# A change to a kernel

A Trainium2 kernel in raw Bass. Each change is traced through the code before it is run; then its result is given, and at the end why.

## The inputs

From the reference program:

~~~python
D_MODEL = 1024
BATCH = 1
SEQ = 512
DEPTH = 2
HEAD_DIM = 64
SCALE = HEAD_DIM ** -0.5
ROPE_THETA = 10000.0
NORM_EPS = 1e-5
BAND = 128
A_HEADS = 8
A_KV_HEADS = 2
A_GROUP = A_HEADS // A_KV_HEADS
CMP_BLOCK = 32
CMP_STRIDE = 16
CMP_HIDDEN = 256
SEL_BLOCK = 64
SEL_TOPK = 16
NSA_WINDOW = 512
NSA_QBLOCK = 64
N_BRANCH = 3
B_HEADS = 8
B_KV_HEADS = 2
B_GROUP = B_HEADS // B_KV_HEADS
B_WINDOW = 128
C_HEADS = 16
C_PATTERNS = ((128, 1), (512, 4), (2048, 16))
A_Q = A_HEADS * HEAD_DIM
A_KV = A_KV_HEADS * HEAD_DIM
A_GATES = A_HEADS * N_BRANCH
B_Q = B_HEADS * HEAD_DIM
B_KV = B_KV_HEADS * HEAD_DIM
EVEN_IN = A_Q + 6 * A_KV + A_GATES + B_Q + 2 * B_KV
EVEN_MIX = A_Q + B_Q
ODD_IN = 3 * C_HEADS * HEAD_DIM
ODD_MIX = C_HEADS * HEAD_DIM
FFN_HIDDEN = -(-8 * D_MODEL // (3 * 256)) * 256
N_EVEN = (DEPTH + 1) // 2
N_ODD = DEPTH // 2
N_EVEN_2 = (DEPTH + 1) // 2
N_ODD_2 = DEPTH // 2
EPS = 1e-6
NEG_INF = -1e30
Q_BLOCK = 128
FOX_WIDTH = D_MODEL // 2
FOX_HEAD_DIM = 64
def setup_inputs(seed=0):
    out = dict(first_inputs(seed))
    for name, value in second_inputs(seed + 1).items():
        if name != "x":
            out[name + "_2"] = value
    return out
def setup_inputs(seed=0):
    import zlib
    import numpy as np
    out = dict(_drawn_inputs(seed))
    spreads = {}
    factors = {'attn_norm': 3.366,
     'cmp_pe_k': 8.0,
     'cmp_pe_v': 5.282,
     'sinks': 5.37,
     'g_mix_post_2': 2.758,
     'g_cross_pre_2': 3.58,
     'g_cross_post_2': 3.038,
     'g_ffn_pre_2': 2.822,
     'g_ffn_post_2': 4.235,
     'c_conv_b_2': 4.156,
     'c_b_a_2': 54.064,
     'c_b_i_2': 23.384}
    for name, (base, spread) in spreads.items():
        noise = np.random.default_rng([zlib.crc32(name.encode()), seed]).standard_normal(out[name].shape)
        drawn = base * np.exp(spread * noise) if base else spread * noise
        out[name] = __import__('jax').numpy.asarray(drawn.astype(out[name].dtype))
    for name, factor in factors.items():
        out[name] = (out[name] * factor).astype(out[name].dtype)
    return out
~~~

## The kernel

This version passes the check below. Parts that the changes do not touch are left out, as marked.

~~~python
from contextlib import ExitStack
import numpy as np
import concourse.bass as bass
from concourse import mybir
P = 128
D = 1024
KT = D // P
T = 512
TB = T // P
MEM = 256
MB = MEM // P
FF = 2816
FJ = FF // P
HD = 64
SCALE = HD ** -0.5
NC_CMP = T // 16 - 1
BLK = 64
CT = 8
CW = CT * P
RING = 4
# ... lines 21 to 47 left out
CMP_CHUNKS = 8
# ... lines 49 to 54 left out
def value_pieces(v):
    at, pieces = v * CW, []
    while at < (v + 1) * CW:
        k, a = divmod(at, V0_COLS)
        n = min(V0_COLS - a, (v + 1) * CW - at)
        pieces.append((k, slice(a, a + n), slice(at - v * CW, at - v * CW + n)))
# ... lines 61 to 75 left out
for _name, _n in [(f"g_{n}", KT) for n in GAINS] + [
        ("sink", 8), ("pe", 32), ("w2v", 128), ("w2k", 256), ("abconv", 12), ("cconv", 32),
        ("cbias", 8), ("ba", 8), ("bi", 8), ("lam", 8), ("bf", 1)]:
    SMALL[_name] = slice(_at, _at + _n)
# ... lines 80 to 83 left out
TOGETHER = {"ab_in": 3, "gu2": 3, "c_u": 3, "gu3": 3, "c_out": 3}
ROWS = ["final", "ab_in", "xo0", "gu2", "dn2", "c_u", "xo1", "gu3", "dn3"]
ADDS = {name: KT - 2 if name in ROWS else KT - 1 for name in SUMS}
class Seq:
# ... lines 88 to 94 left out
    def enter(self, i, first, per):
        self.i, self.per, self.base, self.before = i, per, first * per, self.n
# ... lines 97 to 102 left out
def two_stacks(nc, x_in, mem_in, weights, small_in, tables_in, rope_in, cmpmask_in, sel_dram, out):
# ... lines 104 to 106 left out
    with ctx:
# ... lines 108 to 113 left out
        w_hi = sb("w_hi", [P, RING, CW], f32r)
        w_lo = sb("w_lo", [P, RING, CW], f32r)
# ... lines 116 to 128 left out
        tmpb = sb("tmpb", [P, 2, T])
# ... lines 130 to 140 left out
        def place(name, shape, kib, dt=f32):
            if kib == 0:
                with nc.sbuf_tensor(name, shape, dt) as here:
                    return here
            with nc.sbuf_tensor(name + "_below", [P, int(kib * 256)], f32):
                with nc.sbuf_tensor(name, shape, dt) as here:
                    return here
# ... lines 148 to 174 left out
        q_f = place("q_f", [P, 4, T], 0)
        k_f = place("k_f", [P, 4, T], 8)
        v_tf = place("v_tf", [P, 4, TB, P], 24)
        gated = place("gated", [P, 4, 2 + T], 32)
        conv_f = place("conv_f", [P, 4, T], 41)
        cum = place("cum", [8, T], 57)
        cum_r = place("cum_r", [P, T], 49, f32r)
        sel_r = place("sel_r", [P, 4, P], 53, f32r)
        fw = place("fw", [8, 4, T], 59)
        sel = place("sel", [P, 4, P], 59)
# ... lines 185 to 192 stand in the diff
        i_l = place("i_l", [P, 8, T], 0)
        gate_r = place("gate_r", [P, 8, T], 0)
        y_l = place("y_l", [P, 8, T], 0, f32r)
        u_r = place("u_r", [P, 8, T], 16)
        y_h = place("y_h", [P, 8, T], 16, f32r)
        r_l = place("r_l", [P, 8, T], 32)
        u_h = place("u_h", [P, 8, T], 48, f32r)
        decay = place("decay", [P, 8, T], 48)
        u_l = place("u_l", [P, 8, T], 64, f32r)
        z_u = place("z_u", [P, 4, 3 + T], 80)
        ps = ctx.enter_context(nc.psum_tensor("ps", [P, 8, T], f32))
        S_BANKS, PT_BANKS, MISC = (0, 1, 2), (3, 6), 7
        NORMED_BANKS, RSTD_BANK = (4, 5), 6
        IDLE_BANK = 6
# ... lines 207 to 210 left out
        evac_done = sem("evac_done")
# ... lines 212 to 217 left out
        dve_self = sem("dve_self")
# ... lines 219 to 231 left out
        proj_ready = sem("proj_ready")
# ... lines 233 to 266 left out
        def seg(group, two, opens=True, closes=True):
            return dict(group=group, two=two, opens=opens, closes=closes, begins=False, ends=False, at=0)
        def step(*segs):
            at = 0
            for i, sg in enumerate(segs):
                nk, sunk = sg["two"][0]["nk"], sg["two"][0]["sink"] is not None
                first = at + (16 * i if sunk else 0)
                sg["at"], sg["weights"] = at, slice(first, first + nk)
                sg["sink_at"] = first - 1 if i else first + nk
                sg["exps"] = slice(first - (sunk and i > 0), first + nk + (sunk and i == 0))
# ... lines 277 to 280 left out
        def side_by_side(two):
            places = [(a, *place) for a, u in enumerate(two) for place in u["places"]]
            return [places] if places[0][1] != slice(0, P) else [[place] for place in places]
        def tokens(t):
            return slice(t * P, (t + 1) * P)
# ... lines 286 to 302 left out
        def steps_layer0():
            def pair(branch, t, j):
                first = max(0, t - 1) if branch == "B" else 0
                nk = (t + 1 - first) * P
# ... lines 307 to 309 left out
                for b, h in enumerate((j, j + 4)):
                    rows = slice(b * HD, (b + 1) * HD)
                    q = q_r0[rows, j + (4 if branch == "B" else 0), tokens(t)]
                    k = k_r0[rows, which, first * P:(t + 1) * P]
                    vals = [v_t0[:, which, kb, rows] for kb in range(first, t + 1)]
# ... lines 315 to 330 left out
            both = lambda segs: [step(*segs[i:i + 2]) for i in range(0, len(segs), 2)]
            m1, b0 = both(m1), both(b0)
            steps += [m1[0], b0[0], m1[1], m1[2], b0[1], m1[3]]
            return with_banks(steps + both(b1) + both(b2) + both(b3), (4, 5))
        def steps_causal(q, k, v, halves, scale, banks, forget=False):
            def group(t, half):
                g = new_group(t, half)
                segs = []
                for i in range(4):
                    two, j = [], 4 * half + i
                    for b in range(2):
                        rows = slice(b * HD, (b + 1) * HD)
# ... lines 343 to 356 left out
        def steps_memory(banks):
            def group(t, half):
                two = []
                for a in range(2):
                    h = 2 * half + a
                    qk = [(q_x[:, 2 * h + c, tokens(t)], k_x[:, 2 * h + c, :]) for c in range(2)]
                    places = [(slice(0, P), 2 * a + c,
                               [v_x[:, kb, h * 256 + c * P:h * 256 + (c + 1) * P] for kb in range(MB)])
                              for c in range(2)]
                    two.append(unit(qk, MEM, tab[:, 0:MEM], 1 / 16, places))
# ... lines 367 to 388 left out
        def _(sp):
            def load(c, slot, i=None):
                sp.dma_start(w_raw[:, slot, :],
                             weights[c] if i is None else
                             weights[bass.ds(c, 1)].rearrange("a p n -> p (a n)")).then_inc(w_in[slot], 16)
# ... lines 394 to 417 left out
        def _(pool):
            nc.gpsimd.memset(ones[:], 1.0).then_inc(pool_set, 1)
            def low(slot):
                nc.gpsimd.tensor_tensor(w_lo[:, slot], w_raw[:, slot], w_hi.bitcast(f32)[:, slot],
# ... lines 422 to 441 left out
            def sum_up(name):
                first = list(TOGETHER).index(name) * (KT - 1)
                before = sum(ADDS[n] for n in SUMS[:SUMS.index(name)])
                for m in range(1, KT - 1):
                    pool.wait_ge(sq_ready, first + m + 1)
                    if m > 1:
                        pool.wait_ge(acc_ready, before + m - 1)
                    nc.gpsimd.tensor_tensor(acc[:], acc[:], tmpa[:, m % 2], ALU.add).then_inc(acc_ready, 1)
# ... lines 450 to 483 left out
        def _(pe):
            xl_s, mixl, hl_s = Seq(), Seq(), Seq()
            accs, pairs_seen = Seq(), Seq()
            vtoks = Seq()
            mts, projs, rows_s = Seq(), Seq(), Seq()
            def keep_busy(n, bank):
                for _ in range(n):
                    nc.tensor.matmul(ps[:, bank, 0:2 * P], ones[:], rope[:, 0, 0:2 * P], start=True, stop=True)
            def product(dst, slot, tile, hi, lo, first, last):
                w = slice(tile * P, (tile + 1) * P)
# ... lines 494 to 500 stand in the diff
                    g = g0 + m
                    if i is not None:
                        pe.wait_ge(evac_done, i * RING + (g - 3))
                    elif g >= 4:
                        pe.wait_ge(evac_done, g - 3)
                    for k in range(n_k):
                        c = c0 + m * per_tile + k // CT
                        if k % CT == 0:
                            pe.wait_ge(lo_ready, chunk_at(c + 1, i, RING * per_tile))
                        if m == 0 and ready is not None and (i is None or after_first is None and name not in TOGETHER):
                            ready(k)
# ... lines 512 to 518 stand in the diff
                    pe.wait_ge(evac_done, g0 + n_m - 4)
                    pe.wait_ge(lo_ready, c0 + n_m)
                    for k in range(n_k):
                        ready(k)
                        for m in range(n_m):
                            hi, lo = rhs(m, k)
                            last = product(ps[:, (g0 + m) % 4, 0:n], (c0 + m) % RING, k, hi, lo,
                                           k == 0, k == n_k - 1)
                            if k == n_k - 1:
                                last.then_inc(chunk_done, 1)
                whole = tiles // RING
                first = 0
                together = TOGETHER.get(name, 1)
                if together > 1:
                    side_by_side_tiles(together)
                    for m in range(together, RING):
                        out_tile(m, None, (in_fourth or {1: row_sums, 3: broadcast_rows}) if m == together else {})
                    first = 1
                elif after_first is not None or not looped:
                    for m in range(RING if looped else tiles):
                        out_tile(m, None)
                        if m == 0 and after_first is not None:
                            after_first()
                    if not looped:
                        return
                    first = 1
                if whole - first == 1:
                    for m in range(first * RING, whole * RING):
                        out_tile(m, None)
                elif whole > first:
                    with pe.Fori(first, whole) as i:
# ... lines 550 to 555 left out
            def mix_tiles(hi, lo):
                return lambda m, k: (hi[:, k, :], lo[:, :, k, :])
            def x_tile_ready(k):
                pe.wait_ge(xl_ready, xl_s.next())
            def mix_tile_ready(n):
                def ready(k):
# ... lines 562 to 564 left out
                return ready
            def sum_squares(n=T):
# ... lines 567 to 570 left out
            def sum_squares_and_rows(n=T):
                sum_squares(n)
# ... lines 573 to 576 left out
            def value_tokens(name, steps):
                c0, n_v = CHUNK0[name] + TILES[name], V_CHUNKS[name]
                for v in range(n_v):
                    h, c, slot = v // 4, v % 4, (c0 + v) % RING
                    pe.wait_ge(lo_ready, c0 + v + 1)
                    for t in range(TB):
# ... lines 583 to 585 left out
                        for kk in range(2):
                            k, w = 2 * c + kk, slice(kk * T, (kk + 1) * T)
                            nc.tensor.matmul(bank, xh[:, k, tokens(t)], w_hi[:, slot, w], start=k == 0, stop=False)
                            nc.tensor.matmul(bank, xl[:, k, tokens(t)], w_hi[:, slot, w], start=False, stop=False)
                            last = nc.tensor.matmul(bank, xh[:, k, tokens(t)], w_lo[:, slot, w], start=False,
# ... lines 591 to 595 left out
                    if s == 0:
                        pe.wait_ge(proj_ready, projs.n)
# ... lines 598 to 622 left out
            def broadcast_rows():
                pe.wait_ge(rows_ready, rows_s.n)
                for t in range(TB):
                    last = nc.tensor.matmul(ps[:, MISC, tokens(t)], stat[:, 2, t:t + 1].broadcast_to([P, P]),
                                            ident[:], start=True, stop=True)
                last.then_inc(rstd_ready, 1)
            def scores(steps, s0, s):
# ... lines 630 to 633 left out
                for sg in steps[s]:
                    parts, cols = len(sg["two"][0]["qk"]), slice(sg["at"], sg["at"] + sg["two"][0]["nk"])
# ... lines 636 to 642 left out
            def attention(steps, hooks, last_of=None, begun=0):
                s0 = pairs_seen.n
                pairs_seen.n += len(steps)
                for s in range(begun, len(steps) + LAG):
# ... lines 647 to 650 left out
                    if TURN <= s < len(steps) + TURN:
                        for a in range(2):
# ... lines 653 to 656 left out
                            for sg in steps[s - TURN]:
                                for kb in range(sg["two"][a]["nk"] // P):
                                    first = sg["weights"].start + kb * P
                                    last = nc.tensor.transpose(ps[:, PT_BANKS[a], tokens(sg["at"] // P + kb)],
                                                               pr[:, n % 8, first:first + P], ident[:])
# ... lines 662 to 686 left out
            def compress(q):
# ... lines 688 to 692 left out
                dst = ps[0:BLK, 4 + kv, 0:256]
                for a in range(4):
                    k = 4 * (q % 4) + a
                    w = slice(a * 256, (a + 1) * 256)
                    nc.tensor.matmul(dst, blk_h[:, kv, k, :], w_hi[:, c % RING, w], start=k == 0, stop=False)
                    nc.tensor.matmul(dst, blk_l[:, kv, k, :], w_hi[:, c % RING, w], start=False, stop=False)
                    last = nc.tensor.matmul(dst, blk_h[:, kv, k, :], w_lo[:, c % RING, w],
# ... lines 700 to 721 left out
            for m in range(FIRST_TILES):
                pe.wait_ge(hi_ready, m + 1)
                for k in range(2):
                    if m == 0:
                        x_tile_ready(k)
                    hi, lo = x_tiles(m, k)
                    w = slice(k * P, (k + 1) * P)
                    nc.tensor.matmul(ps[:, BANK0["in_e"] + m, :], w_hi[:, m, w], hi, start=k == 0, stop=False)
                    nc.tensor.matmul(ps[:, BANK0["in_e"] + m, :], w_hi[:, m, w], lo, start=False, stop=False)
            for m in range(FIRST_TILES):
                pe.wait_ge(lo_ready, m + 1)
                for k in range(2):
                    w = slice(k * P, (k + 1) * P)
                    nc.tensor.matmul(ps[:, BANK0["in_e"] + m, :], w_lo[:, m, w], xh[:, k, :], start=False,
                                     stop=False)
            for k in range(2, KT):
                x_tile_ready(k)
                for m in range(FIRST_TILES):
                    last = product(ps[:, BANK0["in_e"] + m, :], m, k, *x_tiles(m, k), False, k == KT - 1)
# ... lines 741 to 744 left out
            for m in range(FIRST_TILES, TILES["in_e"]):
# ... lines 746 to 749 left out
                for k in range(KT):
                    last = product(ps[:, g % 4, :], c % RING, k, *x_tiles(m, k), k == 0, k == KT - 1)
# ... lines 752 to 792 left out
                    last = nc.tensor.matmul(ps[rows, g["bank"], tokens(j)], v_diag[:, a, j, :],
                                            pc_t[:, i % 2, a, :], start=False, stop=True)
                return last
            def first_values():
                c0 = in_e_chunk(TILES["in_e"] - 1) + 1
                pe.wait_ge(evac_done, TILES["in_e"] - 2)
                for v in range(V_CHUNKS["in_e"]):
                    slot = (c0 + v) % RING
                    pe.wait_ge(lo_ready, c0 + v + 1)
                    for t in range(TB):
                        if v == 0 and t == TB - 1:
                            pe.wait_ge(cmp_hid, 1)
                        for k, cols, w in value_pieces(v):
                            bank, xs = ps[:, 3 + t, cols], (slice(None), k, tokens(t))
                            nc.tensor.matmul(bank, xh[xs], w_hi[:, slot, w], start=k == 0, stop=False)
                            nc.tensor.matmul(bank, xl[xs], w_hi[:, slot, w], start=False, stop=False)
                            last = nc.tensor.matmul(bank, xh[xs], w_lo[:, slot, w], start=False, stop=k == KT - 1)
# ... lines 810 to 812 left out
                    if v == 0:
                        second_layer()
                        turn_gates()
                        pe.wait_ge(proj_ready, projs.n)
# ... lines 817 to 824 left out
            def feed_forward(f):
                linear(f"gu{f}", KT, x_tiles, ready=x_tile_ready, after_first=sum_squares)
# ... lines 827 to 829 left out
                linear(f"dn{f}", FJ, lambda m, k: (hh[:, k, :], hl[:, k, :]), ready=hidden_ready)
            linear("out_e", KT, mix_tiles(mix_h0, mix_l0), ready=mix_tile_ready(mts.n))
            feed_forward(0)
            linear("qkv", KT, x_tiles, ready=x_tile_ready, after_first=sum_squares_and_rows)
            projs.n += 16
            value_tokens("qkv", U1)
            attention(U1, {}, begun=BEGUN)
            linear("out_o", KT, mix_tiles(mix_h1, mix_l1), ready=mix_tile_ready(mts.n))
            feed_forward(1)
            norm_rows("ab_in", 5)
            def memory_attention(e):
                def kv_ready(k):
# ... lines 842 to 849 stand in the diff
                    pe.wait_ge(lo_ready, n + 1)
                    for t in range(MB):
                        g = BANK0[name] + TILES[name] + MB * (v // 4) + t
                        if c == 0:
                            pe.wait_ge(evac_done, g - 3)
                        for kk in range(2):
                            k, w = 2 * c + kk, slice(kk * T, (kk + 1) * T)
                            hi, lo = mem_h[:, k, tokens(t)], mem_l[:, k, tokens(t)]
                            nc.tensor.matmul(ps[:, g % 4, :], hi, w_hi[:, n % RING, w], start=k == 0, stop=False)
                            nc.tensor.matmul(ps[:, g % 4, :], lo, w_hi[:, n % RING, w], start=False, stop=False)
                            last = nc.tensor.matmul(ps[:, g % 4, :], hi, w_lo[:, n % RING, w], start=False,
                                                    stop=k == KT - 1)
                    last.then_inc(chunk_done, 1)
                linear(f"xq{e}", KT, x_tiles, ready=x_tile_ready, after_first=sum_squares)
                projs.n += 8
                pe.wait_ge(proj_ready, projs.n)
                attention(UX, {})
                linear(f"xo{e}", KT, x_tiles, ready=mix_tile_ready(mts.n))
                norm_rows(f"gu{2 + e}")
                linear(f"gu{2 + e}", KT, x_tiles, ready=x_tile_ready)
# ... lines 870 to 872 left out
                linear(f"dn{2 + e}", FJ, lambda m, k: (hh[:, k, :], hl[:, k, :]), ready=hidden_ready)
# ... lines 874 to 878 left out
            linear("ab_in", KT, x_tiles, ready=x_tile_ready)
# ... lines 880 to 890 left out
            linear("ab_out", KT, x_tiles, ready=ab_ready,
                   after_first=lambda: (keep_busy(6, IDLE_BANK), sum_squares_and_rows(MEM)))
            memory_attention(0)
            linear("c_u", KT, x_tiles, ready=x_tile_ready)
# ... lines 895 to 904 left out
            for kind, m in REC:
                c, g = REC_CHUNK[kind, m], REC_BANK[kind, m]
                pe.wait_ge(lo_ready, c + 1)
                if kind != "l":
                    rec_bank_free(g)
                    for k in range(KT):
                        last = product(ps[:, g % 4, :], c % RING, k, *x_tiles(m, k), k == 0, k == KT - 1)
                    last.then_inc(chunk_done, 1)
                    continue
                pe.wait_ge(proj_ready, projs.n + 2 * m + 2)
                for q in range(4):
                    rec_bank_free(g + q)
                    for k in range(2):
                        last = product(ps[:, (g + q) % 4, :], c % RING, 2 * q + k, u_h[:, 2 * m + k, :],
# ... lines 919 to 925 left out
            linear("c_out", KT, lambda m, k: (y_h[:, k, :], y_l[:, k, :]),
                   ready=states_ready,
                   in_fourth={0: lambda: sum_squares_and_rows(MEM)})
# ... lines 929 to 951 left out
        def _(act):
# ... lines 953 to 955 left out
            def high(c, i=None, per=0):
# ... lines 957 to 962 left out
                A(w_hi[:, s], w_raw[:, s], ACT.Copy).then_inc(hi_ready, 1)
# ... lines 964 to 993 left out
            def root(n=T):
                act.wait_ge(var_done, n_.var.next())
                A(tmpb[:, 0, 0:n], tmpb[:, 0, 0:n], ACT.Sqrt).then_inc(sd_done, 1)
# ... lines 997 to 1002 left out
            def swap_halves(dst, src, g):
                act.wait_ge(evac_done, g + 1)
                for a in (0, 64):
                    A(dst[a:a + 32], src[a + 32:a + 64], ACT.Copy)
                    last = A(dst[a + 32:a + 64], src[a:a + 32], ACT.Copy)
                last.then_inc(swap_ready, 1)
            def split_mix(g, hi, pairs):
                act.wait_ge(o_done, pairs)
                A(hi[:, 4 * g["half"]:4 * g["half"] + 4, tokens(g["t"])],
                  ps[:, g["bank"], :].rearrange("p (f q) -> p f q", f=4), ACT.Copy).then_inc(mixh_ready, 1)
            def exponential(steps, s0, s, a):
                n, slot = 2 * (s0 + s) + a, (s0 + s) % 4
                act.wait_ge(sm_done, n + 1)
                for i, sg in enumerate(steps[s]):
                    p = pr[:, n % 8, sg["exps"]]
                    last = A(p, p, ACT.Exp, scale=-1.0, bias=negm[:, slot, i, a:a + 1],
                             accum_out=den[:, slot, i, a:a + 1])
                last.then_inc(p_ready, 1)
            def value_tokens(name, dst, steps):
                c0, n_v = CHUNK0[name] + TILES[name], V_CHUNKS[name]
                for v in range(n_v):
# ... lines 1024 to 1030 left out
                    for t in range(TB):
# ... lines 1032 to 1035 left out
                        A(dst[:, v - 3:v + 1, t, :], ps[:, 4 + t, :].rearrange("p (j c) -> p j c", j=4), ACT.Copy,
                          scale=stat[:, 2, t:t + 1]).then_inc(vtok_copied, 1)
            def attention(steps, hooks, hi=xh, begun=0):
                s0 = n_.pairs.n
                n_.pairs.n += len(steps)
                for s in range(begun, len(steps) + LAG):
# ... lines 1042 to 1054 left out
                    for sg in steps[s - LAG] if s >= LAG else []:
                        if sg["ends"]:
                            split_mix(sg["group"], hi, s0 + s - LAG + 1)
                    for hook in hooks.get(s, []):
                        hook()
            def exp_neg_abs(dst, src):
                act.wait_ge(act_in, n_.act_in.next())
                A(dst, src, ACT.Exp, scale=-1.0).then_inc(act_out, 1)
            def gate_up(f):
                name = f"gu{f}"
                c0, g0 = CHUNK0[name], BANK0[name]
                def pair(j, i):
# ... lines 1067 to 1076 left out
                    dst = hh[:, j, :] if i is None else \
                        hh[:, bass.ds(i * 2 + j, 1), :].rearrange("p a t -> p (a t)")
                    A(dst, tmpb[:, j % 2], ACT.Copy).then_inc(hh_ready, 1)
# ... lines 1080 to 1092 left out
            def squares_out(name, y, n_k=1):
                for m in range(KT):
# ... lines 1095 to 1101 left out
                    else:
                        act.wait_ge(chunk_done, CHUNK0[name] + n_k * KT)
# ... lines 1104 to 1122 left out
            def block_half(kv, h, s):
                zv = z_c[h * HD:(h + 1) * HD, kv].rearrange("p (c r s) -> p r c s", r=8, s=2)
                dst = blk[s * HD:(s + 1) * HD]
# ... lines 1126 to 1237 left out
            def publish_memory(e):
                act.wait_ge(mem_in_sem, 16 * (e + 1))
                for m in range(KT):
                    square(mem[:, m], m, MEM)
                    A(mem_h[:, m], mem[:, m], ACT.Copy, scale=gain(f"mem{e}", m)).then_inc(mem_hi, 1)
# ... lines 1243 to 1303 left out
            def sigmoids(n, parts=range(4)):
                c, g = REC_CHUNK["l", n], REC_BANK["l", n]
                for q in parts:
# ... lines 1307 to 1310 left out
                    dst, bias = ((r_l, "ba"), (i_l, "bi"))[q // 2]
# ... lines 1312 to 1321 left out
            def decay_roots(k0):
                act.wait_ge(act_self, k0 // 4 + 1)
                act.wait_ge(proj_ready, PROJ_REC + 8)
# ... lines 1325 to 1356 left out
        def _(dve):
            n_ = Shared()
            V = nc.vector
            fp = lambda t: t.bitcast(f32)
            def mark(ins):
                ins.then_inc(dve_self, 1)
                return n_.dself.next()
            def link(ins):
                dve.wait_ge(dve_self, mark(ins))
            def accumulate(m, n=T):
# ... lines 1367 to 1370 left out
                V.tensor_tensor(acc[:, 0:n], acc[:, 0:n], tmpa[:, m % 2, 0:n], ALU.add).then_inc(acc_ready, 1)
# ... lines 1372 to 1379 left out
            def publish_from_bank(m, name):
                dve.wait_ge(xh_ready, n_.xh.next())
                if m:
                    if m > 1:
                        dve.wait_ge(acc_ready, n_.acc.n)
                    V.tensor_tensor(acc[:] if m == KT - 1 else ps[:, MISC, :], ps[:, MISC, :], tmpa[:, m % 2],
                                    ALU.add).then_inc(acc_ready, 1)
# ... lines 1387 to 1402 left out
            def inverse_rms(dst, eps, n=T):
                dve.wait_ge(ss_done, n_.ss.next())
                V.tensor_scalar(tmpb[:, 0, 0:n], ps[:, MISC, 0:n], 1.0 / D, eps, ALU.mult,
                                ALU.add).then_inc(var_done, 1)
                dve.wait_ge(sd_done, n_.sd.next())
                link(V.reciprocal(dst[:, 0:n], tmpb[:, 0, 0:n]))
            def inverse_rms_columns(eps, n=TB):
                dve.wait_ge(ss_done, n_.ss.next())
                V.tensor_scalar(stat[:, 1, 0:n], ps[:, IDLE_BANK, 0:n], 1.0 / D, eps, ALU.mult,
                                ALU.add).then_inc(var_done, 1)
                dve.wait_ge(sd_done, n_.sd.next())
                return V.reciprocal(stat[:, 2, 0:n], stat[:, 1, 0:n])
            def inverse_rms_rows(eps):
                dve.wait_ge(ss_done, n_.ss.next())
                V.tensor_scalar(stat[:, 1], ps[:, MISC, 0:TB], 1.0 / D, eps, ALU.mult, ALU.add).then_inc(var_done, 1)
# ... lines 1418 to 1427 left out
            def scaled(dst, bank, n=T, r=rstd, rows=P):
                return V.tensor_tensor(dst, bank[0:rows, 0:n], r[0:rows, 0:n], ALU.mult)
            def rotate(dst, src, swapped):
# ... lines 1431 to 1433 left out
                V.tensor_tensor(dst, dst, swapped, ALU.add).then_inc(proj_ready, 1)
# ... lines 1435 to 1448 left out
            def split_mix(g, hi, lo):
                dve.wait_ge(mixh_ready, n_.mixh.next())
                rows, t = slice(4 * g["half"], 4 * g["half"] + 4), g["t"]
                dst = xl[:, rows, tokens(t)] if lo is None else lo[:, t, rows, :]
                V.tensor_tensor(dst, ps[:, g["bank"], :].rearrange("p (f q) -> p f q", f=4),
                                fp(hi)[:, rows, tokens(t)], ALU.subtract).then_inc(mixl_ready, 1)
            def attention(steps, hooks, hi=xh, lo=None):
                s0 = n_.pairs.n
                n_.pairs.n += len(steps)
                for s in range(len(steps) + LAG):
                    slot = (s0 + s) % 4
# ... lines 1460 to 1491 left out
            def gate_up(f):
                name = f"gu{f}"
                c0, g0 = CHUNK0[name], BANK0[name]
                def pair(j, i):
                    for q, dst in ((0, tmpb), (1, tmpa)):
# ... lines 1497 to 1502 left out
                        scaled(dst[:, j % 2], ps[:, (g0 + m) % 4, :]).then_inc(evac_done, 1)
# ... lines 1504 to 1509 left out
                    V.tensor_tensor(at(hl), tmpb[:, j % 2], at(fp(hh)), ALU.subtract).then_inc(hl_ready, 1)
# ... lines 1511 to 1526 left out
            def residual(m, bank):
                return V.tensor_tensor(x[:, m], bank, x[:, m], ALU.add)
# ... lines 1529 to 1537 left out
            def decay_rates():
# ... lines 1539 to 1542 left out
                link(V.tensor_tensor(lp[:, 0], lp[:, 0], lp[:, 2], ALU.add))
                V.tensor_scalar(c4[:], lp[:, 0], 4.0, None, ALU.mult)
                link(V.tensor_scalar(c8[:], lp[:, 0], -8.0, None, ALU.mult))
            def first_low(m):
                dve.wait_ge(xh_ready, n_.xh.next())
                V.scalar_tensor_tensor(out=xl[:, m], in0=x[:, m], scalar=gain("attn0", m), in1=fp(xh)[:, m],
# ... lines 1549 to 1552 left out
            for c in range(FIRST_TILES):
                dve.wait_ge(hi_ready, c + 1)
                V.tensor_tensor(w_lo[:, c], w_raw[:, c], fp(w_hi)[:, c], ALU.subtract).then_inc(lo_ready, 1)
            for m in range(2, KT):
                first_low(m)
            for m in range(1, KT):
# ... lines 1559 to 1561 left out
                V.tensor_tensor(acc[:] if m == KT - 1 else ps[:, FIRST_SUM, :], ps[:, FIRST_SUM, :],
                                tmpa[:, m % 2], ALU.add).then_inc(acc_ready, 1)
# ... lines 1564 to 1566 left out
            for m in range(TILES["in_e"]):
# ... lines 1568 to 1576 left out
                dst = (z_c[:, m] if m < 2 else rot0[:, m % 2, 0] if m < 5
                       else q_p0[:, m - 5] if m < 9 else rot0[:, m % 2, 0] if m < 13 else gate_f[:])
                scaled(dst, bank).then_inc(evac_done, 1)
                if m == 0:
                    inverse_rms_columns(1e-5).then_inc(cols_ready, 1)
                if m in (2, 7):
# ... lines 1583 to 1585 left out
                    V.tensor_tensor(blk[:], blk[:], pe_cols.broadcast_to([P, 16, 62]),
                                    ALU.add).then_inc(blk_added, 1)
                if m in (3, 8):
                    kv = m // 8
                    dve.wait_ge(blk_hi, kv + 1)
                    V.tensor_tensor(blk_l[:, kv, :, 0:62], blk[:], fp(blk_h)[:, kv, :, 0:62], ALU.subtract).then_inc(cmp_blk, 1)
# ... lines 1592 to 1598 left out
                if 2 <= m < 13:
                    out_tile = k_r0[:, m - 2] if m < 5 else q_r0[:, m - 5]
                    pending = (out_tile, dst, rot0[:, m % 2, 1])
                else:
                    dve.wait_ge(evac_done, BANK0["in_e"] + m + 1)
                    V.engine_nop().then_inc(proj_ready, 1)
            dve.wait_ge(cmp_ps, 2)
            for g in range(2):
                rows = slice(g * HD, (g + 1) * HD)
# ... lines 1608 to 1613 left out
            def cmp_scores(i):
# ... lines 1615 to 1618 left out
                mask = cmask[:, t].rearrange("p (o c) -> p o c", o=1).broadcast_to([P, 4, 32])
                for g in range(2):
                    scores = ps[:, MISC, 0:256].rearrange("p (j g c) -> p g j c", j=4, g=2)[:, g]
                    last = V.tensor_tensor(s_c[:, i % 2, 4 * g:4 * g + 4], scores, mask, ALU.add)
# ... lines 1623 to 1625 left out
                V.tensor_tensor(s_c[:, i % 2], s_c[:, i % 2], cst[:, 0].rearrange("p (h o) -> p h o", o=1)
                                .broadcast_to([P, 8, 32]), ALU.subtract).then_inc(cmp_masked, 1)
            def cmp_weights(i):
                t = CMP_ORDER[i]
                dve.wait_ge(cmp_exped, i + 1)
                link(V.tensor_reduce(cst[:, 1], s_c[:, i % 2], AX.X, ALU.add))
# ... lines 1632 to 1635 left out
                V.tensor_tensor(s_c[:, i % 2], s_c[:, i % 2], cst[:, 1].rearrange("p (h o) -> p h o", o=1)
                                .broadcast_to([P, 8, 32]), ALU.mult).then_inc(cmp_norm, 1)
# ... lines 1638 to 1644 left out
            for m, bank in tiles("qkv"):
                if m == 0:
                    inverse_rms(rstd, 1e-5)
                scaled(rot1[:, m % 2, 0], bank).then_inc(evac_done, 1)
# ... lines 1649 to 1675 left out
            def add_normed(y, name, m):
# ... lines 1677 to 1680 left out
                x_updated(V.scalar_tensor_tensor(out=bank, in0=bank, scalar=gain(name, m),
                                                 in1=x[:, m], op0=ALU.mult, op1=ALU.add))
            def copies_out(name, y, n_k=1):
                for m in range(KT):
                    if m < KT - 1:
                        dve.wait_ge(chunk_done, CHUNK0[name] + n_k * (m + 1))
# ... lines 1687 to 1691 left out
            def add_normed_rows(y, name, gname=None):
                x0 = n_.x.n
                def normed(m):
                    if m >= 3:
                        dve.wait_ge(x_ready, x0 + m - 2)
                    return mark(V.tensor_tensor(ps[:, 4 + m % 3, :], y[:, m], ps[:, MISC, :], ALU.mult))
                def add(m, n):
                    dve.wait_ge(dve_self, n)
                    x_updated(V.scalar_tensor_tensor(out=x[:, m], in0=ps[:, 4 + m % 3, :], scalar=gain(name, m),
                                                     in1=x[:, m], op0=ALU.mult, op1=ALU.add))
                add(0, normed(0))
                n = normed(1)
                for m in range(1, KT):
                    after = normed(m + 1) if m < KT - 1 else None
                    add(m, n)
# ... lines 1707 to 1711 left out
            def normed_out(name):
                for m, bank in tiles(name):
                    if m == 0 and name in ("ab_out", "c_out"):
                        inverse_rms(rstd_m, 1e-6, MEM)
                    copy_out(y_mid)(m, bank).then_inc(evac_done, 1)
                    if m == 0 and name in ("ab_out", "c_out"):
                        link(inverse_rms_columns(1e-6, MB))
                    if m:
                        publish_square(m - 1)
                publish_square(KT - 1)
            def publish_memory(e):
                for m in range(KT):
# ... lines 1724 to 1730 stand in the diff
                    if m == 0:
                        inverse_rms(ps[:, RSTD_BANK, :], 1e-6)
                    scaled(k_x[:, m], bank, MEM, rstd_m).then_inc(evac_done, 1)
                    if m >= 2:
                        publish_from_bank(m - 2, f"cross_pre{e}")
                    add_normed(y_mid, f"mix_post{e}", m)
                    dve.wait_ge(evac_done, BANK0[f"xkv{e}"] + m + 1)
                    V.engine_nop().then_inc(proj_ready, 1)
                publish_from_bank(KT - 2, f"cross_pre{e}")
                publish_from_bank(KT - 1, f"cross_pre{e}")
                for h in range(2):
                    dve.wait_ge(chunk_done, CHUNK0[f"xkv{e}"] + TILES[f"xkv{e}"] + 4 * (h + 1))
                    for t in range(MB):
                        g = BANK0[f"xkv{e}"] + TILES[f"xkv{e}"] + MB * h + t
                        V.tensor_scalar(v_x[:, t, h * T:(h + 1) * T], ps[:, g % 4, :], stat[:, 2, t:t + 1], None,
                                        ALU.mult).then_inc(evac_done, 1)
                for m, bank in tiles(f"xq{e}"):
                    if m == 0:
                        inverse_rms(rstd, 1e-6)
                    scaled(q_x[:, m], bank).then_inc(evac_done, 1)
                    dve.wait_ge(evac_done, BANK0[f"xq{e}"] + m + 1)
                    V.engine_nop().then_inc(proj_ready, 1)
# ... lines 1753 to 1760 left out
            def forget_sums():
                link(V.tensor_scalar(fw[:, 0], fw[:, 0], small[0:8, SMALL["bf"]], None, ALU.add))
# ... lines 1763 to 1767 left out
                link(V.tensor_tensor_scan(out=cum[:], data0=fw[:, 0], data1=fw[:, 3], initial=0.0,
                                          op0=ALU.add, op1=ALU.add))
                V.engine_nop().then_inc(act_in, 1)
            for m, bank in tiles("ab_in"):
                if m == 0:
                    inverse_rms_kept(1e-6)
                    link(scaled(fw[:, 0], bank, rows=8))
                    V.engine_nop().then_inc(evac_done, 1)
                    V.memset(fp(cum_r)[:], 0.0)
                    V.memset(gated[:, :, 0:2], 0.0).then_inc(proj_ready, 1)
# ... lines 1778 to 1782 left out
                if m == 5:
                    dve.wait_ge(act_out, n_.act_out.next())
                    for b in range(2):
                        V.tensor_tensor(cum_r[b * HD + 32:b * HD + 40], cum[:], fp(cum_r)[0:8],
# ... lines 1787 to 1789 left out
                if kind in "qk":
                    scaled({"q": q_f, "k": k_f}[kind][:, j], bank).then_inc(evac_done, 1)
                elif kind == "c":
                    scaled(gated[:, j, 2:2 + T], bank).then_inc(evac_done, 1)
                else:
                    scaled(tmpb[:, m % 2], bank).then_inc(evac_done, 1)
                dve.wait_ge(evac_done, BANK0["ab_in"] + m + 1)
                w = lambda a: col("abconv", 3 * j + a)
                if kind == "u":
                    link(V.tensor_tensor(gated[:, j, 2:2 + T], gated[:, j, 2:2 + T], tmpb[:, m % 2], ALU.mult))
                    link(V.tensor_scalar(conv_f[:, j], gated[:, j, 2:2 + T], w(2), None, ALU.mult))
                    for a in (1, 0):
                        ins = V.scalar_tensor_tensor(out=conv_f[:, j], in0=gated[:, j, a:a + T], scalar=w(a),
                                                     in1=conv_f[:, j], op0=ALU.mult, op1=ALU.add)
                        if a:
                            link(ins)
                    ins.then_inc(proj_ready, 1)
                elif kind == "b":
                    dve.wait_ge(proj_ready, PROJ_AB + m)
                    V.tensor_tensor(conv_f[:, j], conv_f[:, j], tmpb[:, m % 2], ALU.mult).then_inc(feat_in, 1)
                    V.engine_nop().then_inc(proj_ready, 1)
                else:
                    V.engine_nop().then_inc(proj_ready, 1)
            def split_conv(j):
                dve.wait_ge(feat_hi, j + 1)
                V.tensor_tensor(xl[:, 4 + j], conv_f[:, j], fp(xh)[:, 4 + j], ALU.subtract).then_inc(feat_ready, 1)
# ... lines 1816 to 1824 left out
            def taken(what, dst):
                dve.wait_ge(chunk_done, REC_CHUNK[what] + 1)
                scaled(dst, ps[:, REC_BANK[what] % 4, :]).then_inc(evac_done, 1)
# ... lines 1828 to 1831 left out
            def conv(m):
# ... lines 1833 to 1835 left out
                link(V.tensor_scalar(u, z[:, 3:3 + T], w(3), col("cbias", m), ALU.mult, ALU.add))
                for a in (2, 1, 0):
                    ins = V.scalar_tensor_tensor(out=u, in0=z[:, a:a + T], scalar=w(a), in1=u,
                                                 op0=ALU.mult, op1=ALU.add)
# ... lines 1840 to 1842 left out
            def conv_low(m):
                dve.wait_ge(u_hi, m + 1)
                V.tensor_tensor(u_l[:, m], ps[:, 4 + m % 3, :], fp(u_h)[:, m], ALU.subtract).then_inc(proj_ready, 1)
            def inputs(n):
                for k in range(2 * n, 2 * n + 2):
                    dve.wait_ge(lru_sig, 2 * n + k + 3)
                    mark(V.tensor_tensor(u_r[:, k], u_r[:, k], i_l[:, k], ALU.mult))
            def scan(k):
                b = ps[:, 4 + k % 4, :]
                dve.wait_ge(lru_act, k + 1)
                link(V.scalar_tensor_tensor(out=b, in0=decay[:, k], scalar=1.0, in1=b, op0=ALU.add, op1=ALU.mult))
                link(V.tensor_tensor(b, b, u_r[:, k], ALU.mult))
                V.tensor_tensor_scan(out=r_l[:, k], data0=decay[:, k], data1=b, initial=0.0, op0=ALU.mult,
                                     op1=ALU.add).then_inc(scanned, 1)
# ... lines 1857 to 1860 left out
            def state_low(k):
                dve.wait_ge(feat_hi, 4 + k + 1)
                V.tensor_tensor(y_l[:, k], r_l[:, k], fp(y_h)[:, k], ALU.subtract).then_inc(feat_ready, 1)
# ... lines 1864 to 1888 left out
            dve.wait_ge(dve_self, n_.dself.n)
# ... lines 1890 to 1895 left out
            dve.wait_ge(dve_self, n_.dself.n)
            V.engine_nop().then_inc(evac_done, 16)
# ... lines 1898 to 1933 left out
    count = ((dist >= 0) & (dist <= 128)).astype(int) + ((dist >= 0) & (dist % 4 == 0)) \
# ... lines 1935 to 1941 left out
    one = np.stack([np.concatenate([cos, cos]), np.concatenate([-sin, sin])], axis=1)
# ... lines 1943 to 1971 left out
def _stream(v):
    e = v["w_in_e"][0]
    part = lambda n: (512 + 128 * n, 640 + 128 * n)
    pairs = lambda base: [(base + 64 * h, base + 64 * h + 64) for j in range(4) for h in (j, j + 4)]
# ... lines 1976 to 1990 left out
    first = np.empty((17 + CMP_CHUNKS, P, CW), np.float32)
    for m in range(TILES["in_e"]):
        first[in_e_chunk(m)] = by_tile[m]
    first[17 + CMP_CHUNKS - V_CHUNKS["in_e"]:] = values.reshape(P, -1, CW).transpose(1, 0, 2)
    for q in range(CMP_CHUNKS):
        first[cmp_chunk(q)] = moving[q]
# ... lines 1997 to 2049 left out
~~~

## The check

Each version is built for the chip and then run in the instruction-level simulator with its race detector on. The run must end, and the outputs must be finite and agree with the reference within bounds. A version can fail by a data race, a semaphore race, a deadlock, NaN or inf, wrong values, a read of memory that it has not written, or a refusal by the build. The simulator fills memory that was never written with NaN and refuses most reads of bytes that still belong to an earlier tile.

## Change 1, to the kernel above

~~~diff
--- before.py
+++ after.py
@@ -185,8 +185,8 @@
         q_x = place("q_x", [P, 8, T], 0)
         k_x = place("k_x", [P, 8, MEM], 16)
         v_x = place("v_x", [P, MB, D], 24)
-        mem_h = place("mem_h", [P, KT, MEM], 32, f32r)
-        mem_l = place("mem_l", [P, KT, MEM], 40, f32r)
+        mem_hl = place("mem_hl", [P, KT, 2, MEM], 32, f32r)
+        mem_h, mem_l = mem_hl[:, :, 0], mem_hl[:, :, 1]
         y_mid = place("y_mid", [P, KT, T], 48)
         mem = place("mem", [P, KT, MEM], 64)
         rstd_m = place("rstd_m", [P, MEM], 87)
@@ -494,7 +494,13 @@
                 nc.tensor.matmul(dst, w_hi[:, slot, w], hi, start=first, stop=False)
                 nc.tensor.matmul(dst, w_hi[:, slot, w], lo, start=False, stop=False)
                 return nc.tensor.matmul(dst, w_lo[:, slot, w], hi, start=False, stop=last)
-            def linear(name, n_k, rhs, n=T, ready=None, after_first=None, looped=True, in_fourth=None):
+            def product_folded(dst, slot, tile, hi, both, first, last):
+                w = slice(tile * P, (tile + 1) * P)
+                nc.tensor.matmul(dst, w_lo[:, slot, w], hi, start=first, stop=False)
+                folded = dst.rearrange("p (a n) -> p a n", a=1).broadcast_to([P, 2, MEM])
+                return nc.tensor.matmul(folded, w_hi[:, slot, w], both, start=False, stop=last)
+            def linear(name, n_k, rhs, n=T, ready=None, after_first=None, looped=True, in_fourth=None,
+                       multiply=product):
                 c0, g0, tiles = CHUNK0[name], BANK0[name], TILES[name]
                 per_tile = -(-n_k // CT)
                 def out_tile(m, i, hooks={}):
@@ -512,7 +518,7 @@
                         if k in hooks:
                             hooks[k]()
                         hi, lo = rhs(m, k)
-                        last = product(ps[:, g % 4, 0:n], c % RING, k % CT, hi, lo, k == 0, k == n_k - 1)
+                        last = multiply(ps[:, g % 4, 0:n], c % RING, k % CT, hi, lo, k == 0, k == n_k - 1)
                         if k % CT == CT - 1 or k == n_k - 1:
                             last.then_inc(chunk_done, 1)
                 def side_by_side_tiles(n_m):
@@ -842,8 +848,8 @@
                     if k == 0:
                         pe.wait_ge(mem_ready, (e + 1) * KT)
                 name = f"xkv{e}"
-                linear(name, KT, lambda m, k: (mem_h[:, k, :], mem_l[:, k, :]), n=MEM,
-                       ready=kv_ready, after_first=sum_squares)
+                linear(name, KT, lambda m, k: (mem_h[:, k], mem_hl[:, k]), n=MEM,
+                       ready=kv_ready, after_first=sum_squares, multiply=product_folded)
                 projs.n += 8
                 for v in range(V_CHUNKS[name]):
                     n, c = CHUNK0[name] + TILES[name] + v, v % 4
@@ -1724,7 +1730,7 @@
                     dve.wait_ge(mem_hi, n_.memh.next())
                     accumulate(m, MEM)
                     V.scalar_tensor_tensor(out=mem_l[:, m], in0=mem[:, m], scalar=gain(f"mem{e}", m),
-                                           in1=fp(mem_h)[:, m], op0=ALU.mult,
+                                           in1=mem_h[:, m].bitcast(f32), op0=ALU.mult,
                                            op1=ALU.subtract).then_inc(mem_ready, 1)
             def memory_attention(e):
                 for m, bank in tiles(f"xkv{e}"):
~~~

### Trace

1. Hunks, in order.
 - Allocation: `mem_h` and `mem_l`, two f32r tensors of `[P, KT, MEM]` at 32 and 40 KiB, become one tensor `mem_hl` `[P, 8, 2, 256]` at 32 KiB, with two views.
 - `product_folded`: two matmuls in place of three. The second has a 512-column moving operand and an output with a repeated dimension.
 - `linear`: a `multiply` parameter defaulting to `product`.
 - `out_tile`: calls `multiply`.
 - `xkv{e}`: passes `(mem_h[:, k], mem_hl[:, k])` and `multiply=product_folded`.
 - DVE `publish_memory`: `fp(mem_h)[:, m]` becomes `mem_h[:, m].bitcast(f32)`.
 - No semaphore or bank number is altered.

2. Space. The new tensor takes 8·2·256·4 = 16384 bytes per partition, 32 to 48 KiB. The old pair took 8192 at 32 and 8192 at 40, the same span. `y_mid` begins at 48, so nothing new is overlapped. For slot k the high half is at 32 KiB + 2048k and the low half 1024 bytes later. At k = 7 the low half ends at 32 KiB + 16384, exactly 48 KiB. This closes.

3. Do the views keep the shapes of the old names? `mem_hl[:, :, 0]` drops the third dimension and leaves `[P, 8, 256]` with a row step of 512 elements. `mem_h[:, m]` is then `[P, 256]`, contiguous. Indexing a view again is a form the code already relies on, as in `ps[:, MISC, 0:256].rearrange(...)[:, g]`. The value-chunk reads `mem_h[:, k, tokens(t)]` and `mem_l[:, k, tokens(t)]` pick 128 columns at 128t, t = 0 and 1, inside the 256-column half. Partitions still come from dim 0 and no access leaves its half.

4. Who writes the bytes before the first read? ScalarE writes the high half: `A(mem_h[:, m], mem[:, m], ACT.Copy, ...).then_inc(mem_hi, 1)`. DVE waits `mem_hi`, reads that half as f32 and writes `mem_l[:, m]` with `.then_inc(mem_ready, 1)`. The bitcast is between two 4-byte types, so address and length stay. PE waits `mem_ready` for `(e + 1) * KT`, which is 8 for e = 0 and 16 for e = 1, at k == 0. All eight low halves are then complete, and each low half follows its high half through `mem_hi`. So `mem_hl[:, k]`, which reads both halves, has both written for every k. The span is equally covered for the second memory load.

5. Is `kv_ready` still reached before the first multiply? In `out_tile` `ready(k)` runs for m = 0 with i None, ahead of `rhs` and `multiply`. The condition asks `i is None and (after_first is None and name not in TOGETHER)` only when i is not None, by `i is None or ...`. For xkv the first tile has i = None, so it is called. Later tiles follow on the same PE queue, after that wait. This closes.

6. Which path does `linear` take? `TILES` for xkv is 8, as `projs.n += 8` and `k_x[:, m]` with eight slots indicate. xkv is not in `TOGETHER`, so `side_by_side_tiles`, which still calls `product`, is not entered. `after_first=sum_squares` is set, so m = 0..3 run unrolled, then `whole - first` = 1 and m = 4..7 run unrolled. Every xkv tile uses `multiply`; other callers get the default and are unchanged.

7. Weights. The new order reads `w_lo` first. Before k = 0, `pe.wait_ge(lo_ready, chunk_at(c + 1, ...))` precedes it. `low` forms `w_lo` from `w_hi`, so both are present. `chunk_done` is attached to the folded matmul, the last of the tile in program order; the Trainium skill's tensor engine page states that MATMULs start and complete in program order, so `w_lo` and `w_hi` of the slot are both free at that increment. The count is one per tile, as before.

8. Operands. `dst` is `ps[:, g % 4, 0:256]`, shape `[P, 256]`. `rearrange` with a = 1 gives `[P, 1, 256]`, and `broadcast_to([P, 2, MEM])` gives `[P, 2, 256]` with step 0 on the middle dimension. The moving `mem_hl[:, k]` is `[P, 2, 256]`, 512 columns, the limit for one moving operand. The output names 256 distinct fp32 words in one bank, so the one-bank rule holds. Types remain f32r in and fp32 PSUM out. The stationary is still `[P, 128]`. No rule on the pages cited forbids a step of 0 on a matmul output, though the skill does not state that one is accepted either.

9. Arithmetic, k = 0. The `w_lo`·hi matmul has `start=True`: it clears the bits of the bank and overwrites columns 0..255, setting their bits. The folded matmul has `start=False`. Columns 0..255 of its stream carry `w_hi`·hi and land on the same 256 words; each bit is set, so each adds. Columns 256..511 carry `w_hi`·lo and land on those words again, adding once more. The sum is `w_lo`·hi + `w_hi`·hi + `w_hi`·lo, the three terms of `product`. At k = 3 there is no start and all three terms add; at k = 7 `stop=True` falls on the folded one.

10. Could the second pass over a word read a value from before the first pass, losing `w_hi`·hi? The Trainium skill's PSUM page says that a matmul without `first_mm` adds where the bit is set, "element by element", and the array streams one column per cycle, so the two visits to a word are 256 columns apart. That supports two additions. The skill's warning against naming an output element twice concerns DMA destinations, not matmuls. If the duplicated words were handled as one gathered read and one scattered write, the large term would vanish and the keys `k_x` would be plainly wrong. No printed line settles that model; it stays the residual risk. The start flag is kept off the folded instruction, as its correctness requires: with it, the second visit would overwrite.

11. Bank use. `ps[:, g % 4, 0:256]` keeps its `evac_done` waits, and the DVE read `scaled(k_x[:, m], bank, MEM, rstd_m)` still covers 256 columns of the same bank after `chunk_done`. The broadcast never reaches columns 256..511, so no further bytes need an owner. No race appears.

12. Weighing. Layout, waits, increments and weight slots close. The riskiest new access is the folded output that visits each PSUM word twice; it closes on the per-element accumulate rule with the bit already set by `nc.tensor.matmul(dst, w_lo[:, slot, w], hi, start=first, stop=False)`. The forecast is a pass, with wrong values as the chief alternative and a refusal of the zero-step output behind it.

Verdict before the run: it passes the check (chance of passing: 58 in 100).

### Result

The version was refused by the build.

~~~text
AssertionError: Matmult output 0 (ps): the access pattern [[4096, 128], [0, 2], [1, 256]] ([step, count] pairs, steps in elements) names some elements more than once. No semaphore wait can go between two writes of one instruction, and bass does not define which of them stays (an accumulating DMA loses additions). Name each element once, or split the instruction into several, each waiting for the one before to complete.
  line 851, in memory_attention: linear(name, KT, lambda m, k: (mem_h[:, k], mem_hl[:, k]), n=MEM,
  line 545, in linear: out_tile(m, None)
  line 521, in out_tile: last = multiply(ps[:, g % 4, 0:n], c % RING, k % CT, hi, lo, k == 0, k == n_k - 1)
  line 501, in product_folded: return nc.tensor.matmul(folded, w_hi[:, slot, w], both, start=False, stop=last)
~~~

## Trying a fix

The message's pattern [[4096, 128], [0, 2], [1, 256]] is `folded` of `product_folded`: 256 fp32 words per partition, each named twice. Steps 8 and 10 saw the repeat but let it through. `broadcast_to([P, 2, MEM])` set it off; the build refuses it whatever the accumulate bits say. A repair must give the 512 streamed columns 512 distinct words and add the halves later. A bank holds 512, so `w_hi` times high and low can fill it, with `w_lo` times high added to the first half. Splitting the matmul would undo the fold, so the halves are added in DVE's `memory_attention`. One `tensor_reduce` there takes a single PSUM tensor; an add of two PSUM halves would break the Trainium skill's PSUM rule. No other printed line has a repeated output.

~~~diff
--- before.py
+++ after.py
@@ -497,7 +497,9 @@
             def product_folded(dst, slot, tile, hi, both, first, last):
                 w = slice(tile * P, (tile + 1) * P)
-                nc.tensor.matmul(dst, w_lo[:, slot, w], hi, start=first, stop=False)
-                folded = dst.rearrange("p (a n) -> p a n", a=1).broadcast_to([P, 2, MEM])
-                return nc.tensor.matmul(folded, w_hi[:, slot, w], both, start=False, stop=last)
+                if first:
+                    nc.tensor.matmul(dst, w_hi[:, slot, w], both, start=True, stop=False)
+                    return nc.tensor.matmul(dst[:, 0:MEM], w_lo[:, slot, w], hi, start=False, stop=False)
+                nc.tensor.matmul(dst[:, 0:MEM], w_lo[:, slot, w], hi, start=False, stop=False)
+                return nc.tensor.matmul(dst, w_hi[:, slot, w], both, start=False, stop=last)
             def linear(name, n_k, rhs, n=T, ready=None, after_first=None, looped=True, in_fourth=None,
                        multiply=product):
@@ -849,5 +851,5 @@
                         pe.wait_ge(mem_ready, (e + 1) * KT)
                 name = f"xkv{e}"
-                linear(name, KT, lambda m, k: (mem_h[:, k], mem_hl[:, k]), n=MEM,
+                linear(name, KT, lambda m, k: (mem_h[:, k], mem_hl[:, k]),
                        ready=kv_ready, after_first=sum_squares, multiply=product_folded)
                 projs.n += 8
@@ -1737,5 +1739,6 @@
                     if m == 0:
                         inverse_rms(ps[:, RSTD_BANK, :], 1e-6)
-                    scaled(k_x[:, m], bank, MEM, rstd_m).then_inc(evac_done, 1)
+                    link(V.tensor_reduce(k_x[:, m], bank.rearrange("p (a n) -> p n a", a=2), AX.X, ALU.add))
+                    scaled(k_x[:, m], k_x[:, m], MEM, rstd_m).then_inc(evac_done, 1)
                     if m >= 2:
                         publish_from_bank(m - 2, f"cross_pre{e}")
~~~

Every output word is now named once. At k = 0 the 512-column matmul starts the whole bank; at k = 7 it stops it. The reduce forms all three terms, `link` orders it before the scaling, and `evac_done` still rises once per tile. The `[P, 2, 256]` operand against 512 columns resembles `mix_tiles`. Risks: `tiles` likely yields the whole bank, and the bitcast of a view in `publish_memory`, which the refusal may have hidden. A pass is likelier. Chance of passing: 80 in 100.

The patched version passed the check.

The run confirms that the patch cures the fault for the check; it was not run on a chip. The fold stays, with its 512 streamed columns in 512 words. Given up is summing the two halves in PSUM: VectorE now adds them by a `tensor_reduce`, linked before `scaled`. That `tiles` yields the whole bank was a guess at a left-out line; the pass bears it out. The matmul order at k = 0 was not tested alone.

## Why change 1 failed

The rule that decides the case is the builder's own, stated in its message: one instruction may not name an output element more than once, since no semaphore wait can separate the two writes. It is applied to the access pattern while the kernel is built, so no wait or semaphore value could have helped.

Before the change `product` kept to it: its three matmuls each named the words of `dst` once, and the accumulation ran across separate instructions.

On a chip. The build refuses this version, so no program exists and nothing reaches a chip.

The trace in hindsight. Step 8 went wrong. It wrote out the step-0 middle dimension of `folded`, went on to "The output names 256 distinct fp32 words" without setting against that the 512 positions in the pattern, and let the operand pass for want of a cited rule against the step of 0. Step 9 stated as fact that the second visit to each word adds once more; the message says that bass does not define which of two such writes stays. Step 10 took up the double naming only as arithmetic, and put aside the DMA page's rule on repeated destination elements as not about matmuls.

`broadcast_to([P, 2, MEM])` on an output was enough to raise the question; the broadcasts printed in the passing kernel, such as `stat[:, 2, t:t + 1].broadcast_to([P, P])` or the `mask`, are all inputs. Step 12 rested on steps 9 and 10 when it said of the folded output that "it closes on the per-element accumulate rule"; it did rank a refusal of the zero-step output, but last.

Step 5 garbles the condition: with `i` None, `i is None or ...` is true at once, so `ready(k)` runs for m = 0, as the step concludes. The layout of step 2 and the tile path of step 6 hold; the patched version keeps both, but now fills columns 256..511 of the bank, which step 11 had left unused.

To carry over. When a change gives an instruction's output a broadcast or step-0 dimension, or rows that overlap, count the positions in the pattern against the distinct elements: the builder refused this matmul output because each element was named twice, even though the intent was to accumulate.
